# A change to a kernel

A Trainium2 kernel in Tile. Each change is traced through the code before it is run; then its result is given, and at the end why.

## The inputs

From the reference program:

~~~python
D_MODEL = 1024
BATCH = 1
SEQ = 256
DEPTH = 2
HEAD_DIM = 64
A_HEADS = 6
A_WIDTH = A_HEADS * HEAD_DIM
B_Q_HEADS = 6
B_KV_HEADS = 2
B_WIDTH = B_Q_HEADS * HEAD_DIM
B_KV_WIDTH = B_KV_HEADS * HEAD_DIM
C_HEADS = 4
C_WIDTH = C_HEADS * HEAD_DIM
D_MIX = A_WIDTH + B_WIDTH + C_WIDTH
IN_SPLITS = (3 * A_WIDTH, A_WIDTH, 2 * A_HEADS, 2 * A_HEADS,
             B_WIDTH, B_KV_WIDTH, B_KV_WIDTH,
             2 * C_WIDTH, C_WIDTH, C_WIDTH, C_WIDTH)
D_IN = sum(IN_SPLITS)
CONV_K = 5
GDN_CHUNK = 64
HGRN_CHUNK = 64
Q_BLOCK = 128
GRID_W = 64
ROPE_AXIS_DIM = HEAD_DIM // 2
ROPE_THETA = 10000.0
MEM_TOKENS = 256
X_HEADS = 4
X_HEAD_DIM = D_MODEL // X_HEADS
D_FF = 2816
N_EXPERTS = 8
TOP_K = 2
D_FF_EXPERT = 3584
MOE_BLOCK = 128
N_DENSE = (DEPTH + 1) // 2
N_MOE = DEPTH // 2
DN_ALPHA = (2 * DEPTH) ** 0.25
DN_BETA = (8 * DEPTH) ** -0.25
LN_EPS = 1e-5
RMS_EPS = 1e-6
kernel_name = 'hybrid_parallel_heads_deepnorm_encoder'
~~~

The reference program's inputs, by name, type and shape:

~~~text
x: float32 [1, 256, 1024]
mem: float32 [1, 256, 1024]
w_in: float32 [2, 1024, 3480]
conv_w: float32 [2, 5, 1152]
gdn_a_log: float32 [2, 2, 6]
gdn_dt_bias: float32 [2, 2, 6]
gdn_norm_w: float32 [2, 64]
q_norm_w: float32 [2, 64]
k_norm_w: float32 [2, 64]
hgrn_lb_logits: float32 [2, 256]
hgrn_norm_w: float32 [2, 64]
w_out: float32 [2, 1024, 1024]
ln1_g: float32 [2, 1024]
ln1_b: float32 [2, 1024]
xq: float32 [2, 1024, 1024]
xk: float32 [2, 1024, 1024]
xv: float32 [2, 1024, 1024]
xo: float32 [2, 1024, 1024]
ln2_g: float32 [2, 1024]
ln2_b: float32 [2, 1024]
ffn_wg: float32 [1, 1024, 2816]
ffn_wu: float32 [1, 1024, 2816]
ffn_wd: float32 [1, 2816, 1024]
moe_router: float32 [1, 1024, 8]
moe_wg: float32 [1, 8, 1024, 3584]
moe_wu: float32 [1, 8, 1024, 3584]
moe_wd: float32 [1, 8, 3584, 1024]
ln3_g: float32 [2, 1024]
ln3_b: float32 [2, 1024]
~~~

## The kernel

This version passes the check below. Parts that the changes do not touch are left out, as marked.

~~~python
import math
from collections import defaultdict
from contextlib import ExitStack, contextmanager
import numpy as np
import concourse.bass as bass
import concourse.tile as tile
from concourse import mybir
from concourse._compat import with_exitstack
F32 = mybir.dt.float32
F32R = mybir.dt.float32r
I32 = mybir.dt.int32
U32 = mybir.dt.uint32
AF = mybir.ActivationFunctionType
OP = mybir.AluOpType
AX = mybir.AxisListType
PSUM = bass.MemoryType.PSUM
P = 128
D = 1024
KT = D // P
S = 256
NH = S // P
L = 2
HD = 64
AH, AW = 6, 384
CH, CW = 4, 256
D_IN = 3480
D_FF = 2816
NE = 8
# ... lines 29 to 41 left out
NX = 1
HSB = 1
# ... lines 44 to 57 left out
HALF = P // 2
LEVELS = (16, 8, 4, 2, 1)
def _constants():
# ... lines 61 to 64 left out
    parts = {}
# ... lines 66 to 72 left out
    parts["iotas"] = np.tile(p[None, :], (P, 1))
    e = np.arange(NE)
    parts["lower"] = np.tile((e[None, :] < e[:, None])[None], (P, 1, 1))
# ... lines 76 to 107 left out
        parts[k] = parts.pop(k)
    cols, where = [], {}
    at = 0
# ... lines 111 to 116 left out
def _tiles():
# ... lines 118 to 121 left out
    def down(i, n):
        return [(i, k, 2, 0, D) for k in range(0, n // P, 2)]
# ... lines 124 to 142 left out
    for name, tiles in _tiles().items():
        at = 0
# ... lines 145 to 149 left out
def tile_encoder(ctx: ExitStack, tc: tile.TileContext, a: dict, out: bass.AP, cw: dict):
    nc = tc.nc
    V, A, G, T, SY = nc.vector, nc.scalar, nc.gpsimd, nc.tensor, nc.sync
# ... lines 153 to 155 left out
    psa = ctx.enter_context(tc.tile_pool(name="psa", bufs=3, space=PSUM))
    psf = ctx.enter_context(tc.tile_pool(name="psf", bufs=1, space=PSUM))
    psb = ctx.enter_context(tc.tile_pool(name="psb", bufs=4, space=PSUM))
# ... lines 159 to 161 left out
    turn = [0]
    pbank = lambda name: bank(psb, "pb", name)
    qbank = lambda name: bank(psa, "pa", name)
    fbank = lambda name: bank(psf, "pf", name)
    def abank(name):
        turn[0] = (turn[0] + 1) % 4
        return bank(psa, "pa", name) if turn[0] else bank(psf, "pf", name)
    ln_end, gate, pieces = [], [-GATED], [PM]
    raws, parts, halves, last_load = [], [], [], []
# ... lines 171 to 175 left out
    def weights(name, bufs=2, side="left", ring=parts):
        with tc.tile_pool(name="W" + name, bufs=bufs, side=side, reuse_waits="tile") as pool:
# ... lines 178 to 182 left out
    cmx = cst.enter_context(tc.tile_pool(name="cmx", bufs=1, reuse_waits="tile"))
# ... lines 184 to 189 left out
    ident = small("ident")
# ... lines 191 to 194 left out
    before = small("before")
# ... lines 196 to 213 left out
    rows = cmx.tile([P, L, 280], F32, name="rows")
# ... lines 215 to 254 left out
    def in_turn(i):
        e = i.ins.engine
        if e in pinned:
            tc.add_manual_dep(i.ins, pinned[e].ins.name, mybir.DependencyInfo(
                mybir.DependencyClass.NoSync, mybir.DependencyReason.DATA), reason="in_turn")
        pinned[e] = i
    def wload(name, i, k0, n0, c0, n1, late=(), whole=None):
        n = n0 * n1
        W = rotate(parts)
        raw = rotate(raws).tile([P, 2048], F32, name="wr")
        at = where[name, i, k0, n0, c0, n1]
# ... lines 266 to 272 left out
        with ExitStack() as es:
# ... lines 274 to 277 left out
            if whole and whole[0] is not None:
                es.enter_context(tc.If(whole[0]))
            for s in (slice(j, j + c) for j in range(0, n, c)):
                act_i = A.activation(h[:, s], raw[:, s], AF.Copy)
                if whole:
                    in_turn(act_i)
                s0, s1 = s.start, s.stop
                if s0 < g:
                    m = slice(s0, min(s1, g))
                    dve_i = V.tensor_sub(l[:, m], raw[:, m], R_(h[:, m]))
                    if whole:
                        in_turn(dve_i)
# ... lines 290 to 293 left out
        return (v(h), v(l), v(raw)) if whole is not None else (v(h), v(l))
    def wload_halves(name, i, k0, n0, c0, n1, cols):
        n = n0 * n1
        raw = rotate(raws).tile([P, 2048], F32, name="wr")
        at = where[name, i, k0, n0, c0, n1]
        SY.dma_start(raw[:, :n], a[name][at:at + P * n].rearrange("(p n) -> p n", p=P))
        raw = raw[:, :n].rearrange("p (a b) -> p a b", a=n0)
        for j in range(2):
            W = halves[0]
            src = raw[:, :, j * n1 // 2:(j + 1) * n1 // 2] if cols else raw[:, j * n0 // 2:(j + 1) * n0 // 2]
            m = n0 if cols else n0 // 2
            h, l = (W.tile([P, 1024], F32R, name=t)[:, :n // 2].rearrange("p (a b) -> p a b", a=m) for t in ("hh", "hl"))
            A.activation(h, src, AF.Copy)
# ... lines 307 to 309 left out
    def run(steps):
        for _ in steps:
            pass
    def together(*parts):
        done = [0.0] * len(parts)
        live = list(range(len(parts)))
        while live:
            i = min(live, key=lambda i: done[i])
            try:
                done[i] = next(parts[i])
            except StopIteration:
                live.remove(i)
    def later(gen, n):
        while True:
            with tc.high_priority(offset=-n):
                i = next(gen, None)
            if i is None:
# ... lines 327 to 332 left out
    def proj_feat_steps(name, i, c0, ncol, xh, xl, evac, bank_=None):
        for c in range(0, ncol, 256):
# ... lines 335 to 339 left out
            for f in range(w // P):
                if small:
                    wh, wl = next(small)
                ps = (bank_ or pbank)("ps_f")
# ... lines 344 to 350 left out
    def proj_tok_steps(name, i, c0, w, xh, xl, evac, banks=None):
        pss = [b("ps_t") for b in banks or (pbank, pbank)]
# ... lines 353 to 366 left out
    def evac_split(h, l, ps):
        return A.activation(h, ps, AF.Copy), V.tensor_sub(l, ps, R_(h))
    def rms_rstd(dst, ss, n, bias=None):
        A.activation(dst, ss, AF.Ln, bias=eps_b, scale=1.0 / n)
        A.activation(dst, dst, AF.Exp, scale=-0.5, bias=z_b if bias is None else bias)
    def slots(pool, tag, size, bufs):
        def g(name, dims, dt=F32):
# ... lines 374 to 379 left out
            return t.rearrange(f"p ({' '.join(names)}) -> p {' '.join(names)}",
                               **{k: v for k, v in zip(names[1:], dims[1:])})
        return g
    def log_sig(dst, src):
        A.activation(dst, src, AF.Exp, scale=-1.0)
        A.activation(dst, dst, AF.Ln, bias=1.0)
    def sigm(dst, src):
        log_sig(dst, src)
        A.activation(dst, dst, AF.Exp, scale=-1.0)
    def mixer(l, xh, xl, kctx):
        wi = ("w_in", l)
        with tc.tile_pool(name=f"mx{l}", bufs=1, reuse_waits="tile") as M, ExitStack() as mctx:
# ... lines 392 to 399 left out
            def ev_conv(f, ps):
# ... lines 401 to 405 left out
                A.activation(cpad[:, 2:S + 2], ps, AF.Copy)
                cv = cwt[:, l, f]
                V.tensor_scalar(qs(f), cpad[:, 0:S], cv[:, 0:1], None, op0=OP.mult)
                for t in range(1, 5):
                    V.scalar_tensor_tensor(qs(f), cpad[:, t:t + S], cv[:, t:t + 1], qs(f),
                                           op0=OP.mult, op1=OP.add)
# ... lines 412 to 428 left out
            def products(w, f0):
                pk = [bank(psa, "pa", w)[:, :AW].rearrange("p (t f i) -> p t f i", t=NH, f=3) for _ in range(2)]
                for hf in range(NH):
                    for h in range(AH):
                        e, f = h % 2, h // 2
                        r = slice(e * 64, e * 64 + 64)
                        for c in range(2):
                            o = slice(c * 64, c * 64 + 64)
                            ts = slice(hf * P + c * 64, hf * P + c * 64 + 64)
                            T.matmul(pk[e][o, hf, f, :], qkv[1][r, f, ts], qkv[f0 // 3][r, f, ts], start=True, stop=True)
                return pk
            def A1():
# ... lines 441 to 444 left out
                V.tensor_add(dt[:, 0], bd[:, :, 12:24], rows[:, l, None, 12:24].to_broadcast([P, NH, 12]))
                V.scalar_tensor_tensor(dt[:, 1], dt[:, 0], -1.0, dt[:, 0], op0=OP.mult, op1=OP.max)
                A.activation(dt[:, 1], dt[:, 1], AF.Exp, scale=-1.0)
                A.activation(dt[:, 2], dt[:, 1], AF.Ln, bias=1.0)
                V.scalar_tensor_tensor(dt[:, 0], dt[:, 0], 0.0, dt[:, 2], op0=OP.max, op1=OP.add)
# ... lines 450 to 466 left out
                pk = products("ps_kk", 3)
# ... lines 468 to 472 left out
                for n, ch in enumerate(chains):
# ... lines 474 to 483 left out
                    for q in range(4):
# ... lines 485 to 488 left out
                        else:
                            A.activation(o, i, AF.Copy)
                V.transpose(f2(rt), f2(rb))
                V.tensor_scalar(wm, rt, -1.0, None, op0=OP.mult)
# ... lines 493 to 500 left out
            def A1c(LT, wm):
# ... lines 502 to 509 left out
                for n, ch in enumerate(chains):
                    one, two = (U, Tt) if ch[1] == 0 else (Tt, U)
                    A.activation(one[ch], wb[:, :, n * 6:n * 6 + 6].rearrange("p j h -> p h j"), AF.Copy)
                    V.transpose(fl(two[ch]), fl(one[ch]))
                Ys = small_t("rb")
                for ch in chains:
# ... lines 516 to 518 left out
                    for q in range(4):
                        r = slice(q * 32, q * 32 + 32)
                        A.activation(u64[r, :, (q % 2) * 32:(q % 2) * 32 + 32], U[ch][r], AF.Copy)
# ... lines 522 to 524 left out
                    for c in range(2):
# ... lines 526 to 529 left out
                        A.activation(Y[t], ps1[t], AF.Copy)
                        for h in range(AH):
                            T.matmul(ps2[s, h, :], Y[t, h, :], U[ch][t, h, :], start=True, stop=True)
                        V.tensor_scalar(u64[s, :, cs], ps2[s], -1.0, None, op0=OP.mult)
                    U64[ch] = u64
                return U64
            def A1b(beta, ld, DB):
                unit(0, 2)
                unit(2, 1)
                pq = products("ps_kq", 0)
# ... lines 540 to 543 left out
                for w in range(2):
                    for hf in range(NH):
                        ps = bank(psa, "pa", "ps_kv")
                        for f in range(3):
                            T.transpose(ps[:, f * P:(f + 1) * P], qkv[1 + w][:, f, hf * P:(hf + 1) * P], ident)
                        A.activation(kv[w][hf], ps[:, :AW].rearrange("p (h d) -> p h d", h=AH), AF.Copy)
# ... lines 550 to 572 left out
            def A2(k_t, v_t, beta, ef, cdp, fb, AT, U64, col_b):
# ... lines 574 to 578 left out
                for hf in range(NH):
                    for d in range(2):
# ... lines 581 to 589 left out
                        A.activation(uv, ps, AF.Copy)
# ... lines 591 to 597 left out
                        for c in range(2):
# ... lines 599 to 606 left out
                            A.activation(wt[:, :, c, :], ps, AF.Copy)
# ... lines 608 to 638 left out
                for hf in range(NH):
# ... lines 640 to 673 left out
                    for f in range(3):
                        T.transpose(ps[:, f * P:(f + 1) * P], oa[:, 2 * f:2 * f + 2].rearrange("p h d -> p (h d)"), ident)
                    o = (slice(None), slice(0, 3), slice(hf * P, hf * P + P))
                    evac_split(mh[o], ml[o], ps[:, :AW].rearrange("p (f t) -> p f t", f=3))
            zs = [g_("zs", (AH, HD)) for _ in range(NH)]
            bd = M.tile([P, NH, 24], F32, name="bd")
            def ev_z(hf, ps):
# ... lines 681 to 683 left out
                G.tensor_mul(zs[hf], zs[hf], rows[:, l, None, 24:88].to_broadcast([P, AH, HD]))
# ... lines 685 to 698 left out
            A.activation(bdT[0:24], pb[0:24, :S], AF.Copy)
            pb = bank(psb, "pb", "ps_bt")[:, :NH * 24].rearrange("p (h c) -> p h c", h=NH)
            for hf in range(NH):
                T.transpose(pb[:, hf], bdT[0:24, hf * P:hf * P + P], ident[0:24, 0:24])
            A.activation(bd, pb, AF.Copy)
# ... lines 704 to 711 left out
            def ev_q(f, ps):
                sgm = g2("sgm", (S,))
                sigm(sgm, ps)
                V.scalar_tensor_tensor(qc[:, f], sgm, 0.125, ps, op0=OP.mult, op1=OP.mult)
# ... lines 716 to 718 left out
            def ev_c0(hf, ps):
                A.activation(vb[:, hf].rearrange("p h d -> p (h d)"), ps[:, 0:128], AF.Copy)
                log_sig(sg[hf][:, 0], ps[:, 128:384])
            def ev_c1(hf, ps):
                log_sig(sg[hf][:, 1], ps[:, 0:256])
                A.activation(ci[:, hf], ps[:, 256:512], AF.Copy)
# ... lines 725 to 731 left out
            halves.append(hst.enter_context(tc.tile_pool(name=f"wh{l}", bufs=2, side="right", reuse_waits="tile")))
# ... lines 733 to 735 left out
            def fill():
                yield from proj_tok_steps(*wi, 3 * AW, AW, xh, xl, ev_z, (qbank, fbank))
                yield from proj_tok_steps(
                    *wi, 1560, 512, xh, xl,
                    lambda hf, ps: A.activation(qk[hf], ps.rearrange("p (h d) -> p h d", h=8), AF.Copy), (qbank, fbank))
# ... lines 741 to 753 left out
            ME = (wst if l == L - 1 else kctx).enter_context(
                tc.tile_pool(name=f"me{l}", bufs=1, side="right", reuse_waits="tile"))
# ... lines 756 to 759 left out
            def more():
# ... lines 761 to 764 left out
            together(A2(*a2), mixer_b(l, M, g2, qk, vb, mh, ml), more())
            rest = lambda: run(memory_v(l, 1, *mem, vx, (qbank, qbank)))
        return mh, ml, kx, vx, rest, ME
    def memory(parts):
        mr = rotate(raws).tile([P, 2048], F32, name="wr").rearrange("p (k t) -> p k t", k=KT)
        SY.dma_start(mr, a["memT"].rearrange("(k p) t -> p k t", p=P))
        for k0 in (0, 4):
            evac_split(*(t[:, k0:k0 + 4] for t in (*parts, mr)))
        return parts
    def memory_k(l, memh, meml, kx):
        n = 0
        for _ in proj_feat_steps("xk", l, 0, D, memh, meml, lambda f, ps: A.activation(kx[:, f], ps, AF.Copy), fbank):
            n += 1
            yield n / 64
    def memory_v(l, c, memh, meml, vx, banks=None):
        n = 0
        for _ in proj_tok_steps("xv", l, c * 512, 512, memh, meml,
                                lambda hf, ps: A.activation(vx[:, hf, c * 512:c * 512 + 512], ps, AF.Copy), banks):
            n += 1
            yield n / 16
    def head_norm(M, o, nh, gate, tag):
# ... lines 786 to 788 left out
        V.tensor_reduce(ss[:, 0], sq, axis=AX.X, op=OP.add)
# ... lines 790 to 792 left out
    def softmax_rows(M, ps, n, scale, pt):
        st = M.tile([P, 3, n], F32, name="sm", bufs=3)
        V.tensor_reduce(st[:, 0], ps, axis=AX.X, op=OP.max)
        V.tensor_scalar(st[:, 0], st[:, 0], -scale, None, op0=OP.mult)
        for i in range(n):
            A.activation(pt[:, i], ps[:, i], AF.Exp, scale=scale, bias=st[:, 0, i:i + 1], accum_out=st[:, 1, i:i + 1])
        V.reciprocal(st[:, 2], st[:, 1])
        for i in range(n):
            V.tensor_scalar(pt[:, i], pt[:, i], st[:, 2, i:i + 1], None, op0=OP.mult)
    def mixer_b(l, M, g_, qk, vb, mh, ml):
        qkT = [M.tile([P, 2, S], F32, name="qkT", bufs=2) for _ in range(2)]
        for hf in range(NH):
# ... lines 805 to 808 left out
            V.tensor_reduce(ss[:, 0], rt, axis=AX.X, op=OP.add)
            rms_rstd(ss[:, 1], ss[:, 0], HD)
            V.tensor_mul(q, q, ss[:, 1, :, None].to_broadcast([P, 8, HD]))
            G.tensor_mul(q[:, 0:6], q[:, 0:6], rows[:, l, None, 88:152].to_broadcast([P, 6, HD]))
            G.tensor_mul(q[:, 6:8], q[:, 6:8], rows[:, l, None, 152:216].to_broadcast([P, 2, HD]))
# ... lines 814 to 826 left out
            for f in range(4):
                T.transpose(ps[:, f], rt[:, 2 * f:2 * f + 2].rearrange("p h d -> p (h d)"), ident)
            for i in range(2):
                A.activation(qkT[i][:, :, hf * P:hf * P + P], ps[:, 2 * i:2 * i + 2], AF.Copy)
        for t in range(3):
            for e in range(2):
# ... lines 833 to 839 left out
                pt = g_("pt", (2, S))
                softmax_rows(M, ps, 2, 0.125, pt)
                pp = bank(psb, "pb", "ps_PT").rearrange("p (k q) -> p k q", k=2)
                for hf in range(NH):
                    for k in range(2):
                        T.transpose(pp[:, k, hf * P:hf * P + P], pt[:, hf, k * P:k * P + P], ident)
                A.activation(PT, pp, AF.Copy)
# ... lines 847 to 851 left out
                evac_split(mh[oe, 3 + h // 2, :], ml[oe, 3 + h // 2, :], po[oe, :S])
                yield (e + 2 * t + 1) / 6
    def mixer_c(l, MS, big, c2, g2, M, sg, qc, ci, cg, oc):
# ... lines 855 to 857 left out
        for hf in range(NH):
            sl = g_("sl", (2, CW))
            A.activation(sl, sg[hf], AF.Exp, scale=-1.0)
            if l > 0:
                V.tensor_mul(sl, sl, lb[:, 1, None, :].to_broadcast([P, 2, CW]))
                V.tensor_add(sl, sl, lb[:, 0, None, :].to_broadcast([P, 2, CW]))
                A.activation(sg[hf], sl, AF.Ln)
            sign = 1.0 if l > 0 else -1.0
            kf.append(g_("kf", (2, CW)))
            V.tensor_scalar(kf[hf], sl, -1.0, 1.0, op0=OP.mult, op1=OP.add)
            lfh.append(M.tile([P, 2, CW], F32R, name="lfh", bufs=2))
            lfl.append(M.tile([P, 2, CW], F32R, name="lfl", bufs=2))
            A.activation(lfh[hf], sg[hf], AF.Copy, scale=sign)
            V.scalar_tensor_tensor(lfl[hf], sg[hf], sign, R_(lfh[hf]), op0=OP.mult, op1=OP.subtract)
        kT = [c2("kT", (2, S)) for _ in range(2)]
        for hf in range(NH):
            ps = bank(psb, "pb", "ps_kT").rearrange("p (d h t) -> p d h t", d=2, h=2)
            for d in range(2):
                for hp in range(2):
                    T.transpose(ps[:, d, hp], kf[hf][:, d, hp * P:hp * P + P], ident)
            for d in range(2):
                A.activation(kT[d][:, :, hf * P:hf * P + P], ps[:, d], AF.Copy)
# ... lines 880 to 883 left out
        for hf in range(NH):
# ... lines 885 to 891 left out
            qd.append(g_("qd", (2, 2, P)))
# ... lines 893 to 908 left out
        for step in range(7):
            for d in range(2):
# ... lines 911 to 922 left out
                else:
                    for hp in range(2):
                        V.scalar_tensor_tensor(sa[m // 4][:, m % 4, hp], sa[n // 4][:, n % 4, hp], cd[d][:, hp, n:n + 1], ps[:, hp],
                                               op0=OP.mult, op1=OP.add)
        pa = M.tile([P, NH, CH, 32], F32, name="pa")
        yield 0.5
        for hf in range(NH):
            tok = slice(hf * P, hf * P + P)
            pss = [bank(psb, "pb", "ps_P")[:, :AW].rearrange("p (l h i) -> p l h i", l=6, h=2) for _ in range(2)]
            for l0, l1 in ((0, 3), (3, 5)):
                X = []
                for d in range(2):
                    X.append(big("X", (3, 2, P)))
# ... lines 936 to 958 left out
            for e in range(2):
# ... lines 960 to 966 left out
                V.tensor_reduce(pa[:, hf, e::2], mk.rearrange("p l h i -> p h i l"), axis=AX.X, op=OP.add)
        for hf in range(NH):
# ... lines 969 to 974 left out
            A.activation(o, po, AF.Copy)
# ... lines 976 to 987 left out
            G.tensor_mul(gt, gt, rows[:, l, None, 216:280].to_broadcast([P, CH, HD]))
            head_norm(MS, o, CH, gt, "c")
    def mixed_c(oc, mh, ml):
        for hf in range(NH):
            ps = bank(psb, "pb", "ps_mC")
            for f in range(2):
                T.transpose(ps[:, f * P:(f + 1) * P], oc[hf][:, 2 * f:2 * f + 2].rearrange("p h d -> p (h d)"), ident)
            o = (slice(None), slice(6, 8), slice(hf * P, hf * P + P))
            evac_split(mh[o], ml[o], ps[:, :CW].rearrange("p (f t) -> p f t", f=2))
# ... lines 997 to 1000 left out
    def affine(e, x, mean, rstd, lp, to=None):
        if e is V:
            to = x if to is None else to
            V.scalar_tensor_tensor(to, x, mean, lp[:, 0], op0=OP.subtract, op1=OP.mult)
            V.scalar_tensor_tensor(to, to, rstd, lp[:, 1], op0=OP.mult, op1=OP.add)
        else:
            G.tensor_scalar(x, x, mean, rstd, op0=OP.subtract, op1=OP.mult)
            G.tensor_mul(x, x, lp[:, 0])
            G.tensor_add(x, x, lp[:, 1])
    def resid_ln(l, i, pool, srcs, rows_ready=None, parts=None):
# ... lines 1011 to 1013 left out
        def add(hf, c, ps):
            xs = x[:, hf, c * 512:c * 512 + 512]
            V.scalar_tensor_tensor(xs, xs, ALPHA, ps, op0=OP.mult, op1=OP.add)
        th, tl = parts() if parts else opT("xT")
        def norm(hf):
# ... lines 1019 to 1023 left out
            for c in range(2):
# ... lines 1025 to 1027 left out
                for k in range(4):
                    T.transpose(ps[:, k, :], x[:, hf, (4 * c + k) * P:(4 * c + k + 1) * P], ident)
                o = (slice(None), slice(4 * c, 4 * c + 4), slice(hf * P, (hf + 1) * P))
                ln_end[:] = evac_split(th[o], tl[o], ps)
        srcs(add, norm)
        gate[0] = FREE0 if i == 0 else FREE
        if rows_ready is not None:
# ... lines 1035 to 1038 left out
    def tok_out(w, xh, xl):
        def srcs(add, norm):
            ws = [[wload(*w, kh * 4, 4, c * 512, 512) for kh in range(2)] for c in range(2)]
            pss = [[bank(psb, "pb", "ps_t") for _ in range(2)] for _ in range(NH)]
            for hf, ks in ((0, range(0, 6)), (1, range(0, HOLD)), (0, range(6, KT)), (1, range(HOLD, KT))):
                ts = slice(hf * P, (hf + 1) * P)
                for c in range(2):
                    ps = pss[hf][c]
                    for k in ks:
                        wh, wl = ws[c][k // 4]
# ... lines 1049 to 1053 left out
                    if ks[-1] == KT - 1:
                        add(hf, c, ps)
# ... lines 1056 to 1058 left out
    def cross(l, mh, ml, kx, vx, rest, ME):
        with (tc.tile_pool(name=f"cx{l}", bufs=1, reuse_waits="tile") as C,
              tc.tile_pool(name=f"lp{l}", bufs=1, reuse_waits="tile") as LP):
            qx = C.tile([P, KT, S], F32, name="qx", tag="qx")
            xh, xl = resid_ln(l, 0, LP, tok_out(("w_out", l), mh, ml), parts=lambda: pair(ME, "xT"))
            rest()
            oh, ol = opT("ox")
            def probs(h):
# ... lines 1067 to 1071 left out
                pt = C.tile([P, NH, S], F32, name="pt", tag="pt", bufs=2)
                softmax_rows(C, ps, NH, 1.0 / 16, pt)
                return pt
            def values(h, pt):
                pp = abank("ps_xp").rearrange("p (k q) -> p k q", k=2)
                for hf in range(NH):
                    for k in range(2):
                        T.transpose(pp[:, k, hf * P:hf * P + P], pt[:, hf, k * P:k * P + P], ident)
                PT = C.tile([P, 2, S], F32, name="PT", bufs=2)
                A.activation(PT, pp, AF.Copy)
# ... lines 1082 to 1086 left out
                evac_split(oh[:, 2 * h:2 * h + 2], ol[:, 2 * h:2 * h + 2], po)
            pt = None
            for h in range(XH):
                proj_feat("xq", l, h * 256, 256, xh, xl,
                          lambda f, ps: A.activation(qx[:, 2 * h + f], ps, AF.Copy))
                if h:
                    values(h - 1, pt)
                pt = probs(h)
            values(XH - 1, pt)
# ... lines 1096 to 1098 left out
            def ready(hf):
                A.activation(tok[0][:, hf], x[:, hf], AF.Copy)
                G.tensor_sub(tok[1][:, hf], x[:, hf], R_(tok[0][:, hf]))
            return resid_ln(l, 1, LP, tok_out(("xo", l), oh, ol), rows_ready=ready), tok
    def ffn(l, i, xh, xl):
        with tc.tile_pool(name=f"ff{l}", bufs=1, reuse_waits="tile") as FP:
            nch = D_FF // 256
            def srcs(add, norm):
                ys = [[bank(psb, "pb", "ps_y") for _ in range(2)] for _ in range(NH)]
                def down(c, hh, hl):
                    dh, dl = wload("ffn_wd", i, 2 * c, 2, 0, D)
                    for hf in range(NH):
                        ts = slice(hf * P, hf * P + P)
                        for k in range(2):
                            b, e = c == 0 and k == 0, c == nch - 1 and k == 1
                            for n in range(2):
                                ns = slice(n * 512, n * 512 + 512)
                                T.matmul(ys[hf][n], hh[:, k, ts], dh[:, k, ns], start=b, stop=False)
                                T.matmul(ys[hf][n], hh[:, k, ts], dl[:, k, ns], start=False, stop=False)
                                T.matmul(ys[hf][n], hl[:, k, ts], dh[:, k, ns], start=False, stop=e)
                        if c == nch - 1:
                            for n in range(2):
                                add(hf, n, ys[hf][n])
                    if c == nch - 1:
                        for hf in range(NH):
                            norm(hf)
                prev = None
                for c in range(nch):
                    hh = FP.tile([P, 2, S], F32R, name="hh", bufs=3)
                    hl = FP.tile([P, 2, S], F32R, name="hl", bufs=3)
                    gs = FP.tile([P, 2, S], F32, name="gs", bufs=2)
                    gu = [wload(w, i, 0, KT, c * 256, 256) for w in ("ffn_wg", "ffn_wu")]
                    for f in range(2):
# ... lines 1132 to 1139 left out
                        sigm(gs[:, f], ps[:, 0])
                        V.tensor_mul(gs[:, f], gs[:, f], ps[:, 0])
                        V.tensor_mul(gs[:, f], gs[:, f], ps[:, 1])
                    A.activation(hh, gs, AF.Copy)
                    V.tensor_sub(hl, gs, R_(hh))
                    if prev:
                        down(*prev)
                    prev = (c, hh, hl)
                down(*prev)
            return resid_ln(l, 2, FP, srcs)
    def moe(l, i, xh, xl, xth, xtl):
        with weights("r3", NX, ring=raws), tc.tile_pool(name="mo", bufs=1, reuse_waits="tile") as O:
            pl = bank(psb, "pb", "ps_rt")[:, :4 * NE].rearrange("p (h w e) -> p h w e", h=NH, w=2)
            ps = bank(psb, "pb", "ps_r")
            for hf in range(NH):
                ts = slice(hf * P, hf * P + P)
                for k in range(KT):
                    T.matmul(pl[:, hf], xh[:, k, ts], rts[:, k], start=k == 0, stop=False, skip_group_check=True)
                    T.matmul(pl[:, hf, 0], xl[:, k, ts], rts[:, k, 0], start=False, stop=k == KT - 1, skip_group_check=True)
            sm = lambda nm: O.tile([P, NH, NE], F32, name=nm)
            bc = lambda ap: ap[:, :, None].to_broadcast([P, NH, NE])
            lg, rank, oh1, oh2, gate, sel = (sm(n) for n in ("lg", "rank", "oh1", "oh2", "gate", "sel"))
            m = O.tile([P, 6, NH], F32, name="m12")
            V.tensor_reduce(lg, pl.rearrange("p h w e -> p h e w"), axis=AX.X, op=OP.add)
            own = lg[:, :, :, None].to_broadcast([P, NH, NE, NE])
            other = lg[:, :, None, :].to_broadcast([P, NH, NE, NE])
            ge = O.tile([P, 2, 2 * P], F32, name="ge", tag="hs", bufs=HSB)
# ... lines 1167 to 1171 left out
            V.tensor_reduce(rank, eq, axis=AX.X, op=OP.add)
            V.tensor_scalar(sel, rank, 1.5, None, op0=OP.is_lt)
            for j, oh in ((0, oh1), (1, oh2)):
                V.tensor_scalar(oh, rank, float(j), None, op0=OP.is_equal)
                V.tensor_mul(gate, lg, oh)
                V.tensor_reduce(m[:, j], gate, axis=AX.X, op=OP.add)
            V.tensor_sub(m[:, 2], m[:, 1], m[:, 0])
            A.activation(m[:, 3], m[:, 2], AF.Exp)
            V.tensor_scalar(m[:, 4], m[:, 3], 1.0, None, op0=OP.add)
            V.reciprocal(m[:, 4], m[:, 4])
            V.tensor_mul(m[:, 5], m[:, 3], m[:, 4])
            V.tensor_mul(oh1, oh1, bc(m[:, 4]))
            V.tensor_mul(oh2, oh2, bc(m[:, 5]))
            V.tensor_add(gate, oh1, oh2)
            pp = ps[:, 16:16 + 4 * NE].rearrange("p (w h e) -> p w h e", w=2, h=NH)
            T.matmul(pp[:, 0], before, sel, start=True, stop=True)
            T.matmul(pp[:, 1], ones, sel, start=True, stop=True)
            slot = sm("slot")
            V.tensor_scalar(slot, sel, -1000.0, 1000.0, op0=OP.mult, op1=OP.add)
            V.tensor_add(slot, slot, pp[:, 0])
            V.tensor_add(slot[:, 1], slot[:, 1], pp[:, 1, 0])
            cnt = O.tile([P, NE + 1], F32, name="cnt")
            cnti = O.tile([P, NE + 1], I32, name="cnti")
            few = O.tile([P, 2, NE], F32, name="few")
            upper = O.tile([P, P], F32, name="upper")
            def counting():
                V.tensor_copy(cnt[:, 0:NE], pp[:, 1, 0])
                V.tensor_add(cnt[:, 0:NE], cnt[:, 0:NE], pp[:, 1, 1])
                V.tensor_reduce(cnt[:, NE:NE + 1], cnt[:, 0:NE], axis=AX.X, op=OP.max)
                in_turn(V.tensor_copy(cnti, cnt))
# ... lines 1202 to 1208 stand in the diff
                packs = sl is slot
                keep = lambda *ins: [in_turn(i) for i in ins if packs]
                pd = O.tile([P, NH, P], F32R, name="pd", tag="pd", bufs=2)
                for hf in range(NH):
                    i = V.tensor_scalar(pd[:, hf], iotas, sl[:, hf, e:e + 1], None, op0=OP.is_equal)
                    keep(i)
                if not pd_end:
                    counting()
                pd_end.append(i)
                many = None
                if packs:
                    load = lambda *on: nc.values_load(cnti[0:1, e:e + 1], engines=[i.engine for i in on], min_val=0, max_val=S)
                    c = load(T)
                    many = c > HALF, load(A, V) > HALF, c <= HALF
                g = act.tile([P, 2, KT, P], F32R, name="xg", tag="opTl" if lane else "opTh")
                gw = O.tile([P, KT, P], F32, name=f"gw{lane}") if packs else None
                at = [None, None]
                def rows_of(n):
                    ns = slice(n * 512, n * 512 + 512)
                    pg = qbank("ps_gr")
# ... lines 1229 to 1235 stand in the diff
                    pg = spare("ps_gt").rearrange("p (k t) -> p k t", k=4)
                    for k in range(4):
                        keep(T.transpose(pg[:, k], at[n][:, k * P:(k + 1) * P], ident))
                    at[n] = pg
                def take(n):
                    ks = slice(4 * n, 4 * n + 4)
                    keep(*evac_split(g[:, 0, ks], g[:, 1, ks], at[n]))
                def take_whole(n):
                    if packs:
                        keep(A.activation(gw[:, 4 * n:4 * n + 4], at[n], AF.Copy))
                return (g[:, 0], g[:, 1], gw), many, (rows_of, turn_rows, take, take_whole)
            def expert_run(lanes, sl, late=False, summed=None):
# ... lines 1248 to 1254 stand in the diff
                            if j == 0:
                                turn(many, i)
                            T.matmul(out, h[:, k], wl, start=False, stop=False)
                            T.matmul(out, l[:, k], wh, start=False, stop=z)
                    def paired():
                        for j in range(0, len(ws), 2):
                            for f in range(2):
# ... lines 1262 to 1269 stand in the diff
                    with tc.If(many[0]) as c:
# ... lines 1271 to 1300 stand in the diff
                            dh, dl, w = ws[f // 2]
# ... lines 1302 to 1308 stand in the diff
                    cols = iotas
                    if many is not None:
                        cols = O.tile([P, P], F32, name="cols")
                        keep(V.scalar_tensor_tensor(cols, upper, few[:, 0, e:e + 1], iotas, op0=OP.mult, op1=OP.add))
                    for hf in range(NH):
                        keep(V.tensor_scalar(pg[:, hf], cols, sl[:, hf, e:e + 1], None, op0=OP.is_equal))
                    yield
                    pT = fbank("ps_pT")
                    for hf in range(NH):
                        keep(T.matmul(pT[:, S:S + 1], pg[:, hf], gate[:, hf, e:e + 1], start=hf == 0, stop=hf == NH - 1))
                    for hf in range(NH):
                        keep(T.transpose(pT[:, hf * P:hf * P + P], pg[:, hf], ident))
                    yield
                    gs = O.tile([P, 1], F32, name="gs", bufs=2)
                    pgT = O.tile([P, S], F32R, name="pgT", tag="pd", bufs=2)
                    keep(A.activation(gs, pT[:, S:S + 1], AF.Copy))
                    keep(A.activation(pgT, pT[:, :S], AF.Copy))
                    yield
                    final = e == steps[-1][0]
                    def take(n):
                        yh = O.tile([P, 512], F32R, name="yh", tag="hh", bufs=2)
                        yl = O.tile([P, 512], F32R, name="yl", tag="hl", bufs=2)
                        keep(A.activation(yh, ye[n], AF.Copy, scale=gs))
                        keep(V.scalar_tensor_tensor(yl, ye[n], gs, R_(yh), op0=OP.mult, op1=OP.subtract))
                        return yh, yl
                    def give(n, yh, yl):
                        pos = [bank(psb, "pb", "ps_co") for _ in range(NH)]
                        for part, last in ((yh, False), (yl, True)):
                            for hf in range(NH):
                                keep(T.matmul(pos[hf], pgT[:, hf * P:hf * P + P], part, start=not last, stop=last))
                        for hf in range(NH):
                            xs = x[:, hf, n * 512:n * 512 + 512]
                            if first:
                                keep(V.scalar_tensor_tensor(xs, xs, ALPHA, pos[hf], op0=OP.mult, op1=OP.add))
                            else:
                                keep(V.tensor_add(xs, xs, pos[hf]))
                            if final and summed:
                                summed(hf, n)
                    if final:
                        for n in range(2):
                            y = take(n)
                            yield
                            give(n, *y)
                        yield
                        return
                    ys = [take(n) for n in range(2)]
                    yield
                    for n in range(2):
                        give(n, *ys[n])
# ... lines 1358 to 1365 stand in the diff
                    for p, q in zip(lanes[1], lanes[0][LEAD:]):
                        steps += [p, q]
                    steps += lanes[1][len(lanes[0]) - LEAD:]
                order, made = [], {}
                for n, step in enumerate(steps):
                    order += [(*step, "g", 0), (*step, "g", 1), (*step, "u", 0), (*step, "u", 1)]
                    if n:
                        order += [(*steps[n - 1], "d", 0), (*steps[n - 1], "d", 1)]
                order += [(*steps[-1], "d", 0), (*steps[-1], "d", 1)]
                def split(n=1):
                    for _ in range(n):
                        if not order:
                            return
                        e, c, w, j = key = order.pop(0)
                        cond = () if counts[e] is None else counts[e][1:2]
                        held = ()
                        if late and (e, c) == steps[0]:
                            cond, held = (None,), ln_end[:1]
                        if w == "d":
# ... lines 1385 to 1393 stand in the diff
                        ye[:] = [pbank("ps_ye") for _ in range(2)]
# ... lines 1395 to 1401 stand in the diff
                when = lambda n, point, f, *args: todo[n, point].append(lambda: f(*args))
                def at(n, point):
                    for f in todo.pop((n, point), ()):
                        f()
                def begin(e, lane, spare):
                    gs, many, job = gather(e, sl, lane, spare)
                    counts[e] = many
                    states[e] = gs, many, job, []
                def end(e):
                    _, many, _, ye = states[e]
                    states[e] = combine(e, many, ye, late and e == steps[0][0])
                    go(states[e])
                job = lambda e, i, n: states[e][2][i](n)
                more = lambda e: go(states[e])
                begin(steps[0][0], 0 if late else 1, pbank)
                for lane, of in enumerate(lanes):
                    for e in dict(of):
                        n = steps.index((e, 0))
                        if n:
                            when(n - 1, "G", begin, e, lane, fbank)
                            when(n - 1, "T", job, e, 0, 0)
                            when(n - 1, "U", job, e, 1, 0)
                            when(n - 1, "U", job, e, 0, 1)
                            when(n - 1, "F", job, e, 2, 0)
                            when(n - 1, "F", job, e, 3, 0)
                            when(n - 1, "D", job, e, 1, 1)
                            when(n - 1, "S", job, e, 2, 1)
                            when(n - 1, "S", job, e, 3, 1)
                for e in {e: 0 for e, c in steps}:
                    n = steps.index((e, NC - 1))
                    when(n, "T", end, e)
                    when(n, "U", more, e)
                    when(n, "S", more, e)
                    if n + 1 < len(steps):
                        when(n + 1, "M", more, e)
                        when(n + 2, "G", more, e)
                        when(n + 2, "U", more, e)
                split(2)
                e = steps[0][0]
                for f, n in zip((0, 0, 1, 2, 1, 2, 3, 3), (0, 1, 0, 0, 1, 1, 0, 1)):
                    job(e, f, n)
                split(2)
# ... lines 1444 to 1481 stand in the diff
            shift = O.tile([P, 1], F32, name="shift")
            def stats(hf, n):
                return V.bn_stats(st[:, hf, n], x[:, hf, n * 512:n * 512 + 512])
            def finish():
                normed = rotate(raws).tile([P, 2048], F32, name="wr").rearrange("p (h d) -> p h d", h=NH)
                for hf in range(NH):
                    V.bn_aggr(mv[:, hf, 0:2], st[:, hf])
                A.activation(mv[:, :, 2], mv[:, :, 1], AF.Sqrt, bias=lne_b)
                V.reciprocal(mv[:, :, 3], mv[:, :, 2])
                V.scalar_tensor_tensor(shift, mv[:, 0, 0:1], -1.0, mv[:, 0, 3:4], op0=OP.mult, op1=OP.mult)
                for hf in range(NH):
                    for n in range(2):
                        ns = slice(n * 512, n * 512 + 512)
                        xs, to = x[:, hf, ns], normed[:, hf, ns]
                        if hf == 0 and n == 1:
                            A.activation(to, xs, AF.Identity, bias=shift, scale=mv[:, hf, 3:4])
                            G.tensor_mul(to, to, lp[:, 0, ns])
                            G.tensor_add(to, to, lp[:, 1, ns])
                        else:
                            affine(V, xs, mv[:, hf, 0:1], mv[:, hf, 3:4], lp[:, :, ns], to)
                        SY.dma_start(out[hf * P:(hf + 1) * P, n * 512:n * 512 + 512], to)
            expert_run((range(NE // 2), range(NE // 2, NE)), slot, late=True, summed=lambda hf, n: in_turn(stats(hf, n)))
# ... lines 1504 to 1508 left out
            with tc.If(big > P):
                for e in range(NE):
                    ce = nc.values_load(cnti[0:1, e:e + 1], min_val=0, max_val=S)
                    with tc.If(ce > P):
                        expert_run([[e]], slot2)
# ... lines 1514 to 1518 left out
    with tc.tile_pool(name="xin", bufs=1) as xin:
        xt = xin.tile([P, KT, S], F32, name="xt")
        for k0 in (0, 4):
            ks = slice(k0, k0 + 4)
            SY.dma_start(xt[:, ks], a["xT"].rearrange("(k p) t -> p k t", p=P)[:, ks])
            evac_split(xh[:, ks], xl[:, ks], xt[:, ks])
    KX = ctx.enter_context(tc.tile_pool(name="kx", bufs=1, side="right", reuse_waits="tile"))
    raws.append(KX)
    wst = ctx.enter_context(ExitStack())
    wst.enter_context(weights("a", side="right"))
    for l in range(L):
# ... lines 1530 to 1535 left out
        last = l == L - 1
        if last:
            cst.close()
        more = ctx.enter_context(ExitStack())
        more.enter_context(weights(f"r{l}", NRAW - 2 if last else RB, ring=raws))
        more.enter_context(weights(f"c{l}", WL if last else WB))
        x2 = cross(l, mh, ml, kx, vx, rest, ME)
        kctx.close()
        raws.append(KX)
# ... lines 1545 to 1550 left out
        if not last:
            more.close()
def layout(inputs):
    f = {k: np.asarray(v) for k, v in inputs.items()}
    c, where = _constants()
    rows = np.concatenate([f["gdn_a_log"].reshape(L, 12), f["gdn_dt_bias"].reshape(L, 12), f["gdn_norm_w"],
                           f["q_norm_w"], f["k_norm_w"], f["hgrn_norm_w"]], 1)
    arrays = {
        "consts": c, "rows": rows, "lbl": f["hgrn_lb_logits"],
# ... lines 1560 to 1564 left out
    for k, tiles in _tiles().items():
# ... lines 1566 to 1582 left out
~~~

## The check

Each version is built for the chip and then run in the instruction-level simulator with its race detector on. The run must end, and the outputs must be finite and agree with the reference within bounds. A version can fail by a data race, a semaphore race, a deadlock, NaN or inf, wrong values, a read of memory that it has not written, or a refusal by the build. The simulator fills memory that was never written with NaN and refuses most reads of bytes that still belong to an earlier tile. Tile gives a tile its slot at its first write; tiles of one tag take their slots in the order in which the code first writes them, while other ready work may be reordered; a deadlock over slots is found when the kernel is built. The race detector takes semaphore waits and drains, with what follows from them, as order. Queue order serves between TensorE's matmuls and transposes, except in the row-tile case below; on another engine it does not order a compute instruction's write after an earlier compute instruction's read, whatever the distance. It also counts as data races, when nothing orders them, two engines on one PSUM bank and 32-partition quadrant, reads included; two matmuls from different row tiles of one tiling mode into one bank and quadrant; and two Pool instructions in which different Q7 cores both read or both write the same 16 partitions, the cores being counted from each operand's start partition. A wait on an engine's compute instruction covers its earlier compute instructions. Most reads of SBUF or PSUM bytes last written under another tensor's name are refused, padding included.

## Change 1, to the kernel above

~~~diff
--- before.py
+++ after.py
@@ -1202,7 +1202,7 @@
                 V.tensor_scalar(few[:, 0], cnt[:, 0:NE], HALF + 0.5, None, op0=OP.is_lt)
                 V.tensor_scalar(few[:, 1], few[:, 0], -1.0, 1.0, op0=OP.mult, op1=OP.add)
                 V.tensor_scalar(upper, iotas, HALF - 0.5, -float(HALF), op0=OP.is_gt, op1=OP.mult)
-            slot2 = sm("slot2")
+            slot2 = sel
             V.tensor_scalar(slot2, slot, -float(P), None, op0=OP.add)
             pd_end = []
             def gather(e, sl, lane, spare):
@@ -1229,7 +1229,7 @@
                     for i, src in enumerate((xth, xtl)):
                         for hf in range(NH):
                             keep(T.matmul(pg, pd[:, hf], src[:, hf, ns], start=i + hf == 0, stop=i + hf == NH))
-                    rows = O.tile([P, 512], F32, name="rows", tag="fe", bufs=2)
+                    rows = O.tile([P, 512], F32, name="rows", tag="fe" if spare is pbank else "hs", bufs=2 if spare is pbank else HSB)
                     keep(A.activation(rows, pg, AF.Copy))
                     at[n] = rows
                 def turn_rows(n):
@@ -1248,7 +1248,7 @@
                 NC = FE // 512
                 pend = []
                 turn = lambda many, *ins: [in_turn(i) for i in ins if many is not None]
-                def products(many, ws, h, l, hw, fold=None):
+                def products(many, ws, h, l, hw):
                     def passes():
                         for j, (out, k, wh, wl, _, b, z) in enumerate(ws):
                             i = T.matmul(out, h[:, k], wh, start=b, stop=False)
@@ -1262,8 +1262,6 @@
                                 out, k, _, _, w, _, _ = ws[j + f]
                                 T.matmul(out[f * HALF:f * HALF + HALF], hw[:, k, :HALF], w, start=ws[j][5], stop=ws[j + 1][6],
                                          skip_group_check=True)
-                        if fold:
-                            fold()
                     if many is None:
                         passes()
                         return
@@ -1271,30 +1269,31 @@
                         passes()
                     with c.Else():
                         paired()
-                def folds(e, pt):
+                def taken(pt):
                     fe = O.tile([P, 512], F32, name="fe", tag="fe", bufs=2)
-                    in_turn(A.activation(fe, pt, AF.Copy))
-                    return lambda: T.matmul(pt[:HALF], fold[e], fe, start=False, stop=True, skip_group_check=True)
-                def gates(gs, pt, ws, many, fo):
+                    in_turn(A.activation(fe, pt, AF.Copy)) if sl is slot else A.activation(fe, pt, AF.Copy)
+                    return fe
+                def gates(gs, pt, ws, many):
                     todo = []
                     for kh in range(2):
                         wh, wl, w = ws[kh]
                         for k4 in range(4):
                             k = kh * 4 + k4
                             todo.append((pt, k, wh[:, k4], wl[:, k4], w[:, k4], k == 0, k == KT - 1))
-                    products(many, todo, *gs, fo)
-                def turned(many, hs):
-                    pT = fbank("ps_hT").rearrange("p (f t) -> p f t", f=4)
-                    turn(many, *[T.transpose(pT[:, f], hs[:, f * P:f * P + P], ident) for f in range(4)])
-                    hw = None
-                    if many is not None:
-                        hw = O.tile([P, 4, P], F32, name="hw", bufs=1)
-                        turn(many, A.activation(hw, pT, AF.Copy))
+                    products(many, todo, *gs)
+                def turned(many, e, fes):
+                    pTs = [new("ps_hT").rearrange("p (f t) -> p f t", f=4) for new in (fbank, qbank)]
+                    for pT, fe in zip(pTs, fes):
+                        turn(many, *[T.matmul(pT[:, f], fe[:, f * P:f * P + P], fold[e], start=True, stop=True) for f in range(4)])
+                    hs = O.tile([P, 4, P], F32, name="hs", tag="hs", bufs=HSB)
+                    turn(many, A.activation(hs, pTs[0], AF.Silu))
+                    hw = O.tile([P, 4, P], F32, name="hw", bufs=1)
+                    turn(many, V.tensor_mul(hw, hs, pTs[1]))
                     hh = O.tile([P, 4, P], F32R, name="hh", tag="hh", bufs=2)
                     hl = O.tile([P, 4, P], F32R, name="hl", tag="hl", bufs=2)
-                    turn(many, *evac_split(hh, hl, pT))
+                    turn(many, *evac_split(hh, hl, hw))
                     return hh, hl, hw
-                def down(many, c, cols, rows, hs, ye, ws, fo):
+                def down(many, c, cols, rows, hs, ye, ws):
                     todo = []
                     for n in cols:
                         for f in rows:
@@ -1302,7 +1301,7 @@
                             b, z = c == 0 and f == 0, c == NC - 1 and f == 3
                             ns = slice(n * 512, n * 512 + 512)
                             todo.append((ye[n], f, dh[:, f % 2, ns], dl[:, f % 2, ns], w[:, f % 2, ns], b, z))
-                    products(many, todo, *hs, fo)
+                    products(many, todo, *hs)
                 def combine(e, many, ye, first):
                     keep = lambda *ins: turn(many, *ins)
                     pg = O.tile([P, NH, P], F32, name="pg", tag="pd", bufs=2)
@@ -1358,8 +1357,13 @@
                         yield
                 fold, counts = {}, {}
                 def folding(e):
-                    fold[e] = O.tile([P, HALF], F32, name="fold", bufs=2)
-                    V.tensor_scalar(fold[e], ident[:, HALF:], few[:, 0, e:e + 1], None, op0=OP.mult)
+                    if sl is not slot:
+                        fold[e] = ident
+                        return
+                    fold[e] = O.tile([P, P], F32, name="fold", bufs=2)
+                    lo, hi = slice(0, HALF), slice(HALF, P)
+                    V.scalar_tensor_tensor(fold[e][:, lo], ident[:, hi], few[:, 0, e:e + 1], ident[:, lo], op0=OP.mult, op1=OP.add)
+                    V.tensor_scalar(fold[e][:, hi], ident[:, hi], few[:, 1, e:e + 1], None, op0=OP.mult)
                 lanes = [[(e, c) for e in lane for c in range(NC)] for lane in lanes]
                 steps = lanes[0][:LEAD] if len(lanes) > 1 else lanes[0]
                 if len(lanes) > 1:
@@ -1385,9 +1389,9 @@
                             made[key] = wload("moe_wd", i * NE + e, 4 * c + 2 * j, 2, 0, D, (), cond)
                         else:
                             made[key] = wload("moe_w" + w, i * NE + e, j * 4, 4, c * 512, 512, held, cond)
-                def down_steps(many, e, c, hs, ye, by_cols=False):
+                def down_steps(many, e, c, fes, ye, by_cols=False):
                     split()
-                    parts = turned(many, hs)
+                    parts = turned(many, e, fes)
                     split()
                     yield
                     if c == 0:
@@ -1395,7 +1399,7 @@
                     ws = [made.pop((e, c, "d", j)) for j in range(2)]
                     for j in range(2):
                         cols, rows = ((j,), range(4)) if by_cols else (range(2), (2 * j, 2 * j + 1))
-                        down(many, c, cols, rows, parts, ye, ws, None)
+                        down(many, c, cols, rows, parts, ye, ws)
                         yield
                 go = lambda gen: next(gen) if gen else None
                 todo, states = defaultdict(list), {}
@@ -1444,38 +1448,35 @@
                 prev = None
                 for n, (e, c) in enumerate(steps):
                     gs, many, _, ye = states[e]
-                    if c == 0 and many is not None:
+                    if c == 0:
                         folding(e)
                     ptg, ptu = qbank("ps_gu"), qbank("ps_gu")
                     ws = [[made.pop((e, c, w, j)) for j in range(2)] for w in "gu"]
                     last = down_steps(*prev) if prev else None
-                    gates(gs, ptg, ws[0], many, None)
+                    gates(gs, ptg, ws[0], many)
                     at(n, "G")
                     go(last)
                     at(n, "T")
-                    fg = folds(e, ptg) if many is not None else None
-                    gates(gs, ptu, ws[1], many, fg)
+                    fes = [taken(ptg)]
+                    gates(gs, ptu, ws[1], many)
                     at(n, "U")
                     split()
-                    fu = folds(e, ptu) if many is not None else None
+                    fes.append(taken(ptu))
                     at(n, "F")
                     go(last)
-                    if fu:
-                        with tc.If(many[2]):
-                            in_turn(fu())
+                    prev = many, e, c, fes, ye
+                    if n == len(steps) - 1:
+                        final = down_steps(*prev, by_cols=True)
+                        go(final)
                     at(n, "D")
                     go(last)
-                    hs = O.tile([P, 512], F32, name="hs", tag="hs", bufs=HSB)
-                    turn(many, A.activation(hs, ptg, AF.Silu))
                     split()
                     at(n, "S")
                     split()
-                    turn(many, V.tensor_mul(hs, hs, ptu))
                     at(n, "M")
                     split()
-                    prev = many, e, c, hs, ye
-                last, comb = down_steps(*prev, by_cols=True), states[prev[1]]
-                for gen in last, last, comb, last, comb, comb:
+                last, comb = final, states[prev[1]]
+                for gen in last, comb, last, comb, comb:
                     go(gen)
             st = act.tile([P, NH, 2, 6], F32, name="bst", bufs=2)
             mv = act.tile([P, NH, 4], F32, name="mv", bufs=2)
~~~

### Trace

1. The hunks in the diff's order.
- `slot2 = sel`: the [P,NH,NE] tile `sel` is reused.
- `rows`: tag "hs" (HSB = 1) when `spare` is not `pbank`, else "fe" (2).
- `products`: the `fold` argument and its call go.
- `folds` becomes `taken`, which only copies a PSUM bank to `fe`. `gates` loses `fo`.
- `turned` takes two `fe` tiles and runs four [128x128] matmuls against `fold[e]` into each of one `fbank` and one `qbank`. It then does Silu to `hs` (tag "hs"), a multiply to `hw` (bufs=1), and a split to hh/hl.
- `down` loses `fo`.
- `folding`: [P,P], bufs=2, or `ident` for the overflow run.
- `down_steps` passes `fes`.
- Main loop: the gate work at D/S/M goes. At the last step `final = down_steps(*prev, by_cols=True); go(final)` runs before `at(n, "D")`, and the tail loses one `last`.

2. `slot2 = sel`. Is `sel` still needed? Its printed readers are the two `pp` matmuls and the first `slot` op, all before the overwrite. `counting` reads `pp`, not `sel`. The write after the TensorE reads is a tracked dependency. No later printed reader wants the old value.

3. Fold arithmetic. With few = 1, `paired` fills rows 0:64 with even terms and 64:128 with odd ones. Output column t < 64 is fe[t] + 1*fe[t+64], and column t >= 64 is multiplied by `few[:, 1]` = 0. With few = 0 the matrix is the identity. Gate and up are both folded before Silu and product, and transposing first does not change an elementwise product. For the overflow run `ident` is a plain transpose. The values are right.

4. Operand legality. `taken` reads PSUM on ScalarE into SBUF. `V.tensor_mul(hw, hs, pTs[1])` has one PSUM input. The fold ops have SBUF inputs, all from partition 0, plus a [P,1] scalar. Each matmul writes 128 fp32 columns, and the four fill exactly one 2 KiB bank. Each has start=True, but nothing accumulates between them, so clearing bits harms nothing (the Trainium skill, PSUM page: `first_mm` clears bits, not data). `fold` adds 2 x 256 bytes per partition. The pool total cannot be formed from the printed lines.

5. Tag "hs" with one slot, middle step. G: `turned` writes `hs`, read by the `hw` multiply. T: `rows_of(0)` writes it. U: `turn_rows(0)` reads it, then `rows_of(1)` writes it. D: `turn_rows(1)` reads it. The next `hs` comes at G of n+1. Each use is read before the next first write in code order. `ge`, the tag's first tile, is consumed before the run. At the last step no gather jobs exist, since they sit at n-1 of some (e,0). The tag closes.

6. Bank tag "pa", three slots, middle step. `ptg` is first written, then at G `pTs[1]`, then at T `pg`. `ptg` is copied by `taken`, and `ptu` needs a slot. `pTs[1]` is freed by the V multiply emitted at G, so a slot exists. At U another `pg` follows, the previous one having been read by the `rows` copy. This is lighter than before, as `ptg` was formerly held until S.

7. `hw`, one slot, last step. `turned` for the last step now writes a new `hw` before `go(last)` at D emits the previous step's second `down`, which reads the old `hw` on TensorE. Does that close a cycle? Those matmuls need old hh/hl/hw and `ws`, popped at F, none of which comes after the new `hw` write. They are pinned on TensorE only behind the new `pTs` matmuls. So `hw` alone merely waits, provided those `pTs` matmuls can run.

8. Can they? `pTs[0]` comes from `fbank`, that is pool `psf` with bufs=1 and one tag "pf". At the last step, n = len(steps)-1, the last expert's (e, NC-1) also schedules `when(n, "T", end, e)`, `when(n, "U", more, e)` and `when(n, "S", more, e)`.
- T: `combine` builds `pg` and yields.
- U: `pT = fbank("ps_pT")`; its matmuls and transposes write it, then it yields.
- F: nothing touches it.
- then `go(final)`: `turned` takes `fbank("ps_hT")`.
- S: only here are `A.activation(gs, pT[:, S:S + 1], ...)` and `A.activation(pgT, pT[:, :S], ...)` emitted, the readers that free "pf".

9. Is the ScalarE order free to put those two readers first? In the main run `many` is not None, so `turn(many, A.activation(hs, pTs[0], AF.Silu))` goes through `in_turn`, which adds an edge from the previous pinned ScalarE instruction. `combine`'s `keep` is `turn(many, ...)`, so `gs` and `pgT` are pinned behind that Silu. The chain:
- first `ps_hT` matmul needs the "pf" slot, hence `gs` and `pgT` done;
- `gs` and `pgT` come after Silu(hs, pTs[0]) on ScalarE;
- Silu needs the `ps_hT` matmuls.

It closes on itself. The other slot order is not open either, because first writes of one tag follow the code, and the `pT` matmuls are pinned earlier on TensorE.

10. Did the earlier placement have this? There the last `turned` ran from the tail loop, after S, with `pT` already read. In middle steps `turned` runs at G, before `pT` is first written at U, and `gs`/`pgT` come at S, before the next G. Only the last step puts a "pf" use between U and S. The overflow run has `many` None and no pins there, so its ScalarE reads may move ahead; it does not save the main run.

11. Remaining places. The tail sequence `last, comb, last, comb, comb` matches: `final` has two downs left, and `combine` has its two takes/gives and its closing yield. `folding` is at c == 0, with bufs=2 for two interleaved lanes. With `sl` not `slot`, `fold[e] = ident` needs no tile.

12. Weighing. Values, legality and the "hs" sharing hold. The single-slot bank "pf" at the last step of the main run forms a cycle through pinned ScalarE order. It does not depend on timing or on token counts, and it should be found while the schedule is built, before any numeric result. The forecast is a deadlock.

Verdict before the run: it deadlocks (chance of passing: 4 in 100).

### Result

The version deadlocked.

~~~text
DeadlockException: Deadlock detected!
Tile ps_hT_20460 (needed by I-20462, InstMatmult from kernel.py::1287) is waiting for a slot of tag 'pf' of pool 'psf' (bufs=1); all of that tag's slots are held by ps_pT_20418.
If the tiles on a line above must be live at the same time, raise bufs= for their tag or give some of them another tag.
  line 1580, in kernel: with tile.TileContext(nc, schedule_with_timeline_sim=True) as tc:
~~~

## Trying a fix

Steps 8 to 10 already found this cycle. The message's waiting `ps_hT_20460`, written by I-20462 at 1287, is the last `turned`'s `fbank` bank. Its holder `ps_pT_20418` is `combine`'s. Tag 'pf' of 'psf' has bufs=1, and `gs` and `pgT`, pinned behind the new Silu, are its readers. `go(final)` must follow them.

~~~diff
--- before.py
+++ after.py
@@ -1466,11 +1466,11 @@
                     go(last)
                     prev = many, e, c, fes, ye
-                    if n == len(steps) - 1:
-                        final = down_steps(*prev, by_cols=True)
-                        go(final)
                     at(n, "D")
                     go(last)
                     split()
                     at(n, "S")
+                    if n == len(steps) - 1:
+                        final = down_steps(*prev, by_cols=True)
+                        go(final)
                     split()
                     at(n, "M")
~~~

At "S" the copies `gs` and `pgT` now enter the ScalarE order before the last Silu, so "pf" frees without needing it. The old `hw` is also last read at D, before its successor. At the last step no gather uses "hs", and the tail still finds two downs left in `final`. The main new risk is a second fault that the deadlock hid; the printed orders show none, so a pass is likely. Chance of passing: 82 in 100.

The patched version passed the check.

The run confirms that `go(final)` after the "S" jobs ends the deadlock, and that the SBUF total and the other shared slots pass. It does not test the overflow run apart, and the patched version was not run on a chip. The patch cures the fault for the check. It gives up a part of the change: the last `turned` no longer precedes the previous step's second `down`. Moving the last expert's third `combine` step ahead of `go(final)` would put the same two readers first and keep that order.

## Why change 1 failed

The deciding rule comes from the code (`in_turn` and a one-slot tag) together with slots going in first-write order: a tile's slot is free only after its last reader, so that reader must not be pinned behind an instruction that needs the next tile. The kernel before the change was protected because the last `turned` ran in the tail, after "S".

On a chip. The build stops while the instructions are being ordered, so no program exists and nothing reaches a chip.

The trace in hindsight. The forecast was right, by the right cause. Steps 8 and 9 decided it.

Step 10 is false where it says "Only the last step puts a "pf" use between U and S". Gather steps also do: `when(n - 1, "D", job, e, 1, 1)` runs `turn_rows` on `fbank`. Only at the last step is the use shown to meet a live `pT`. Whether a gather step meets one depends on `LEAD`, whose value is left out, and the patched version, which passed, keeps those jobs.

The patched version bears out steps 2 to 6 in the simulator, for values only in the branches that the run's token counts took: `slot2 = sel`, the fold values, the shared "hs" slot and the three "pa" banks. It does not test step 7, because it writes the new `hw` after the previous step's second `down`. That the overflow run alone would escape the cycle was not run.

To carry over. When a generator step moves earlier in a pinned schedule, list for each tag it takes which tiles hold its slots there. Where none is free, check that some holder's readers can all run without waiting, through pins or data, for an instruction that needs the new tile.
